# Adaptive-norm decoder layer: convolution, spatial gating, gated feed-forward, on prompt and samples

A Trainium2 kernel in Tile, and a series of changes to it. Each change is traced through the code, then its result is given.

The kernel streams weight blocks from DRAM through seven `raw` slots, splits those of class `Blk` into `hi` and `lo` float32r parts on the scalar and vector engines, and multiplies them with split activations as three matmuls per product. The list `steps` fixes the order of blocks; the main loop loads seven stream entries ahead, splits coming blocks, and runs each one, while `later` and `drain` slip queued work between matmuls. The tensor engine keeps written order throughout, and from the opening loads until `wA[3]` the scalar, vector and sync engines do too. The first `wA` blocks work on `x` before its root mean square is known: `sinkA` keeps the raw sums with the shift's product in columns `T` onward, `rescale` applies `S["rb1"]`, and a later sink finishes `part[m]`. Tiles share slots by tag, and a tile gets its slot at its first write.

## The inputs

The reference program's inputs, by name, type and shape:

~~~text
x_prompt: float32 [1, 256, 2048]
x_sample: float32 [8, 4, 2048]
state_conv: float32 [1, 8, 2, 1024]
c_prompt: float32 [1, 2048]
c_sample: float32 [8, 2048]
g_mix: float32 [1, 2048]
g_ffn: float32 [1, 2048]
w_ada: float32 [1, 2048, 12288]
b_ada: float32 [1, 12288]
w_in: float32 [1, 2048, 9216]
w_conv: float32 [1, 3, 1024]
g_v: float32 [1, 1024]
w_sg: float32 [1, 8, 128, 128]
b_sg: float32 [1, 8, 128]
w_pa: float32 [1, 1024, 2048]
w_pb: float32 [1, 1024, 2048]
w_out: float32 [1, 2048, 2048]
w_ffn_in: float32 [1, 2048, 11264]
w_ffn_out: float32 [1, 5632, 2048]
g_final: float32 [2048]
~~~

## The kernel

This version passes the check below.

~~~python
import contextlib
import numpy as np
import concourse.bass as bass
from concourse import mybir
F32 = mybir.dt.float32
F32R = mybir.dt.float32r
BF16 = mybir.dt.bfloat16
ALU = mybir.AluOpType
AF = mybir.ActivationFunctionType
P = 128
D = 2048
T = 288
TP = 256
TU = T + 10
NB = 8
NS = 4
NC = 9
DFF = 5632
SLOTS = 92
RAW = 7
SEG = 4
SPB = 4
GK = 0.7978845608028654
GC = 0.044715
EPS = 1e-6
C_BADA, C_GMIX, C_SEL, C_SELK, C_ID, C1_END = np.cumsum([0, 96, 16, 36, 18, 128]).tolist()
C_GFFN, C_GFIN, C_WCONV, C_STATE, C_MASK, C_MASKS, C2_END = np.cumsum([0, 16, 16, 24, 128, 128, 32]).tolist()
ADA_UNITS = [
    ("aA", (16, 16, 0, 0), 2, 4),
    ("aC", (18, 18, 2, 2), 3, 2),
    ("aD", (21, 21, 5, 5), 3, 2),
    ("aE", (24, 28, 8, 12), 4, 1),
    ("a2", (32, 36, 40, 44), 4, 1),
    ("a3", (48, 52, 56, 60), 4, 1),
    ("a4", (64, 68, 72, 76), 4, 1),
    ("a5", (80, 84, 88, 92), 4, 1),
]
TB = (0, 128, 160)
ROOTLESS = 32
LATER = 48
XCUT = (0, 2, 6, 10, 14, 16)
STREAMS = {
    "wA": (0, 2, 8),
    "wB": (2, 3, 4),
    "wX": (5, 3, 4),
    "wC": (2, 6, 2),
    "wD": (8, 8, 2),
    "pa": (0, 8, 2),
    "pb": (0, 8, 2),
    "wo": (0, 16, 1),
    "fk": (0, 4, 4),
    "fi": (0, 16, 1),
    "f0": (0, 11, 1),
    "f1": (11, 11, 1),
    "f2": (22, 11, 1),
    "f3": (33, 11, 1),
}
def decoder_kernel(tc, d):
    nc = tc.nc
    from contextlib import ExitStack
    with ExitStack() as es:
        def pool(name, bufs=1, **kw):
            return es.enter_context(tc.tile_pool(name=name, bufs=bufs, **kw))
        pc = pool("const")
        pw = pool("wstream")
        pslot = pool("slots", SLOTS)
        ptmp = pool("tmp", 5)
        pps = pool("psum", 4, space=bass.MemoryType.PSUM)
        with tc.manual_schedule(engines={nc.tensor.engine}):
            _body(tc, nc, d, pc, pw, pslot, ptmp, pps)
def _body(tc, nc, d, pc, pw, pslot, ptmp, pps):
    ids = [0]
    def nm(s):
        ids[0] += 1
        return f"{s}_{ids[0]}"
    def const(name, shape, dt=F32):
        return pc.tile(shape, dt, tag=name, name=name)
    def slot(dt=F32, shape=(P, T)):
        return pslot.tile(list(shape), dt, tag="s", name=nm("s"), padded_shape=[P, TU])
    def tmp(n=T):
        return ptmp.tile([P, n], F32, tag="t", name=nm("t"), padded_shape=[P, TU])
    def psmain():
        return pps.tile([P, 512], F32, tag="main", name=nm("pm"), bufs=4)
    def psmisc():
        return pps.tile([P, 512], F32, tag="misc", name=nm("px"), bufs=3)
    V, A, G, PE, SY = nc.vector, nc.scalar, nc.gpsimd, nc.tensor, nc.sync
    ct = const("ct", [P, 16, NC])
    A.dma_start(ct, d["c"])
    cp1 = const("cp1", [P, C1_END])
    A.dma_start(cp1, d["cpack1"])
    cp = const("cp", [P, C2_END])
    bada = cp1[:, C_BADA : C_BADA + 96]
    gmix = cp1[:, C_GMIX : C_GMIX + 16]
    gffn = cp[:, C_GFFN : C_GFFN + 16]
    gfin = cp[:, C_GFIN : C_GFIN + 16]
    wconv = cp[:, C_WCONV : C_WCONV + 24].rearrange("p (m k) -> p m k", k=3)
    state = cp[:, C_STATE : C_STATE + 128].rearrange("p (m b k) -> p m b k", m=8, k=2)
    ident = cp1[:, C_ID : C_ID + 128]
    mask = cp[:, C_MASK : C_MASK + 128]
    masks = cp[:, C_MASKS : C_MASKS + 32]
    sel = cp1[:, C_SEL : C_SEL + 36]
    selk = cp1[:, C_SELK : C_SELK + 18]
    x = const("x", [P, 16, T])
    def load_x(i):
        a, b = XCUT[i : i + 2]
        SY.dma_start(x[:, a:b, :], d["x"][:, a:b, :])
    ones = const("ones", [P, P])
    V.memset(ones, 1.0)
    mhalf = const("mhalf", [P, 16])
    V.memset(mhalf, -0.5)
    cs = const("cs", [P, 16, 32])
    V.memset(cs, 0.0)
    ctt = const("ctt", [P, 16, NC])
    A.activation(ctt, ct, AF.Tanh, scale=0.5)
    V.scalar_tensor_tensor(ctt, ctt, 1.0, ct, ALU.add, ALU.mult)
    V.tensor_scalar(cs[:, :, :NC], ctt, 0.5, None, ALU.mult)
    mod = const("mod", [P, 96, NC])
    gm1 = const("gm1", [P, 16, NC])
    gm2 = const("gm2", [P, 16, NC])
    zout = const("zout", [P, 8, 18])
    class SquareSum:
        def __init__(self):
            self.acc, self.last = None, None
        def add(self, a):
            q = tmp() if self.last is not None else ptmp.tile([P, T], F32, tag="acc", name=nm("acc"), bufs=1)
            A.activation(q, a, AF.Square)
            if self.last is not None:
                if self.acc is None:
                    self.acc = self.last
                else:
                    V.tensor_tensor(self.acc, self.acc, self.last, ALU.add)
            self.last = q
    def token_rstd(ss, n, half=False, gaps=None):
        got = {}
        steps = [lambda: sums(got, ss, 0), lambda: sums(got, ss, 3), lambda: roots(got, n, half)]
        for f, gap in zip(steps, gaps or (0, 0, 0)):
            if gaps:
                later(f, gap)
            else:
                f()
        return got
    def sums(got, ss, c):
        if c == 0:
            got["ps"] = psmisc()
        square_sum(got["ps"], ss.last if c else ss.acc, c, True, True)
    def square_sum(ps, a, c, first, last):
        for tb, o in enumerate(TB):
            PE.matmul(
                ps[:, c + tb : c + tb + 1],
                a[:, o : o + 128],
                ones[:, 0:1],
                start=first,
                stop=last,
                skip_group_check=True,
            )
    def roots(got, n, half, both=True):
        ps = got["ps"]
        r = got["r"] = ptmp.tile([P, 3], F32, tag="r", name=nm("r"), bufs=2)
        e = ptmp.tile([P, 3], F32, tag="e", name=nm("e"), bufs=2)
        V.tensor_scalar(e, ps[:, 0:3], 1.0 / n, EPS, ALU.mult, ALU.add)
        if both:
            V.scalar_tensor_tensor(e, ps[:, 3:6], 1.0 / n, e, ALU.mult, ALU.add)
        G.tensor_tensor(r, e, mhalf[:, 0:3], ALU.pow)
        if half:
            V.tensor_scalar(r, r, 0.5, None, ALU.mult)
    def rstd_bcast(got):
        r = got["r"]
        ps = psmisc()
        for tb in range(3):
            a = 0 if tb < 2 else 96
            PE.matmul(
                ps[:, TB[tb] + a : TB[tb] + 128],
                r[a:, tb : tb + 1].to_broadcast([P - a, P]),
                ident[a:, a:],
                start=True,
                stop=True,
            )
        return ps[:, :T]
    def triple(out, w, a, first, last):
        (wh, wl), (ah, al) = w, a
        PE.matmul(out, wh, ah, start=first, stop=False)
        PE.matmul(out, wh, al, start=False, stop=False)
        lh = PE.matmul(out, wl, ah, start=False, stop=last)
        since[0] += 1
        return lh
    pending, since = [], [0]
    def later(f, gap=0):
        if not pending:
            since[0] = 0
        pending.append((f, gap))
    def drain(force=False):
        while pending and (force or since[0] >= pending[0][1]):
            since[0] = 0
            pending.pop(0)[0]()
    def sam(ap):
        return ap.rearrange("p (b s) -> p b s", s=NS)
    def bc4(ap):
        return ap.unsqueeze(2).to_broadcast([P, NB, NS])
    def split(a, n=T):
        hi = slot(F32R, (P, n))
        A.copy(hi, a)
        lo = slot(F32R, (P, n))
        V.tensor_tensor(lo, a, hi.bitcast(F32), ALU.subtract)
        return hi, lo
    def normed(kt, rb):
        t = slot()
        V.tensor_tensor(t, x[:, kt, :], rb, ALU.mult)
        return t
    def modulate(ks, get, gm, sh0, out):
        hs, his = {}, {}
        def affine(k, t):
            h = tmp()
            hi = slot(F32R)
            A.activation(
                h[:, :TP], t[:, :TP], AF.Identity, bias=mod[:, sh0 + k, 0:1], scale=gm[:, k, 0:1]
            )
            V.tensor_tensor(sam(h[:, TP:]), sam(t[:, TP:]), bc4(gm[:, k, 1:]), ALU.mult)
            V.tensor_tensor(sam(h[:, TP:]), sam(h[:, TP:]), bc4(mod[:, sh0 + k, 1:]), ALU.add)
            A.copy(hi, h)
            hs[k], his[k] = h, hi
        def finish_(k):
            lo = slot(F32R)
            V.tensor_tensor(lo, hs[k], his[k].bitcast(F32), ALU.subtract)
            out[k] = (his[k], lo)
        ts = {}
        n = len(ks)
        for i in range(n + 2):
            if i < n:
                ts[i] = get(ks[i])
            if 1 <= i <= n:
                affine(ks[i - 1], ts.pop(i - 1))
            if i >= 2:
                finish_(ks[i - 2])
    def residual(m, ps, gt0):
        t = tmp()
        V.tensor_tensor(sam(t[:, TP:]), sam(ps[:, TP:T]), bc4(mod[:, gt0 + m, 1:]), ALU.mult)
        V.scalar_tensor_tensor(x[:, m, :TP], ps[:, :TP], mod[:, gt0 + m, 0:1], x[:, m, :TP], ALU.mult, ALU.add)
        V.tensor_tensor(x[:, m, TP:], t[:, TP:], x[:, m, TP:], ALU.add)
    def gelu2(a):
        q = tmp()
        A.activation(q, a, AF.Square)
        V.tensor_scalar(q, q, GC, 1.0, ALU.mult, ALU.add)
        V.tensor_tensor(q, q, a, ALU.mult)
        A.activation(q, q, AF.Tanh, scale=GK)
        V.scalar_tensor_tensor(a, q, 1.0, a, ALU.add, ALU.mult)
    class Step:
        defer = False
        raw = None
        parts = None
    class Ada(Step):
        cur = {}
        def __init__(self, unit, blk):
            self.name, self.fb, self.nq, self.nk = unit
            self.blk = blk
        def load(self):
            self.ks = 2 if self.fb[0] == self.fb[1] else 1
            n = self.nk * 512 * self.nq // self.ks
            self.raw = pw.tile([P, n], F32, tag="raw", name=nm("raw"), bufs=RAW, padded_shape=[P, 2048])
            w = 1024 if self.name == "aA" else n
            for o in range(0, n, w):
                SY.dma_start(self.raw[:, o : o + w], d[self.name][self.blk][:, o : o + w])
        def split(self):
            pass
        half = None
        def run(self):
            w, ks = self.nq * 128, self.ks
            if self.blk == 0:
                Ada.cur[self.name] = pps.tile([P, 512], F32, tag="ada", name=nm("ada"), bufs=1)
            acc = Ada.cur[self.name]
            for k in range(self.nk // ks):
                if self.half and 2 * k * ks == self.nk:
                    self.half()
                for j in range(4):
                    kt = self.blk * self.nk + k * ks + j % ks
                    o = (k * 4 + j) * w
                    PE.matmul(
                        acc[32 * j : 32 * j + 32, :w],
                        cs[:, kt, :],
                        self.raw[:, o : o + w],
                        start=(kt < ks),
                        stop=(kt >= 16 - ks),
                        tile_position=(0, 32 * j),
                        skip_group_check=True,
                    )
            if (self.blk + 1) * self.nk == 16 and not self.defer:
                self.tail()
        def tail(self, gap=3, scaled=None, copied=None):
            w, ks, acc = self.nq * 128, self.ks, Ada.cur[self.name]
            ev = ptmp.tile([P, 512], F32, tag="ev", name=nm("ev"), bufs=1)
            A.copy(ev[:, :w], acc[:, :w])
            if copied:
                warm(2)
                copied()
            def rest():
                ps = psmisc()
                sl, ng = (sel, 4) if ks == 1 else (selk, 2)
                c = ng * NC
                for q in range(self.nq):
                    PE.matmul(ps[:, c * q : c * q + c], ev[:, 128 * q : 128 * q + 128], sl, start=True, stop=True)
                pv = ps[:, : c * self.nq].rearrange("p (q j i) -> p q j i", j=ng, i=NC)
                for j in range(ng):
                    f, nq = self.fb[j * ks], self.nq
                    V.tensor_tensor(
                        mod[:, f : f + nq, :],
                        pv[:, :, j, :],
                        bada[:, f : f + nq].unsqueeze(2).to_broadcast([P, nq, NC]),
                        ALU.add,
                    )
                    if scaled and j == 0:
                        scaled()
            if gap:
                later(rest, gap)
            else:
                rest()
    class Blk(Step):
        def __init__(self, name, idx, rhs, sink):
            self.name, self.idx, self.rhs, self.sink = name, idx, rhs, sink
            self.k0, self.nk, self.nm = STREAMS[name]
        def load(self, a0=0, a1=None):
            n = self.nk * self.nm * 128
            self.raw = self.raw or pw.tile([P, n], F32, tag="raw", name=nm("raw"), bufs=RAW, padded_shape=[P, 2048])
            for a in range(a0, a1 or n, self.cut or n):
                e = min(n, a + (self.cut or n))
                SY.dma_start(self.raw[:, a:e], d[self.name][self.idx][:, a:e])
        cut, width, outer, pace = None, T, False, None
        def split(self, most=99):
            n = self.nk * self.nm
            nseg = -(-n // SEG)
            per = -(-n // nseg)
            self.parts = self.parts or []
            for s in range(len(self.parts), n, per):
                if most == 0:
                    return
                most -= 1
                e = min(n, s + per)
                w = (e - s) * 128
                hi = pw.tile([P, w], F32R, tag="hi", name=nm("hi"), bufs=SPB, padded_shape=[P, SEG * 128])
                A.copy(hi, self.raw[:, s * 128 : e * 128])
                lo = pw.tile([P, w], F32R, tag="lo", name=nm("lo"), bufs=SPB, padded_shape=[P, SEG * 128])
                V.tensor_tensor(lo, self.raw[:, s * 128 : e * 128], hi.bitcast(F32), ALU.subtract)
                for i in range(e - s):
                    self.parts.append((hi[:, i * 128 : i * 128 + 128], lo[:, i * 128 : i * 128 + 128]))
        def run(self):
            if self.outer:
                return self.run_outer()
            for j in range(self.nm):
                ps = psmain()
                for k in range(self.nk):
                    triple(
                        ps[:, : self.width], self.parts[j * self.nk + k], self.rhs(self.k0 + k), k == 0, k == self.nk - 1
                    )
                    if k < self.nk - 1:
                        drain()
                self.sink(self.idx * self.nm + j, ps)
                if self.pace:
                    self.pace(j)
                drain()
        def run_outer(self):
            pss = [psmain() for _ in range(self.nm)]
            h = self.nk // 2
            for k0 in (0, h):
                for j, ps in enumerate(pss):
                    for k in range(k0, k0 + h):
                        triple(ps[:, :T], self.parts[j * self.nk + k], self.rhs(self.k0 + k), k == 0, k == self.nk - 1)
            for j, ps in enumerate(pss):
                self.sink(self.idx * self.nm + j, ps)
            drain()
    class KBlk(Blk):
        def run(self):
            if self.idx == 0:
                S["kps"] = [psmain() if j else psmisc() for j in range(self.nm)]
            nb = 16 // self.nk
            for k in range(self.nk):
                ah, al = self.rhs(self.idx * self.nk + k)
                first, last = self.idx + k == 0, self.idx == nb - 1 and k == self.nk - 1
                for j in range(self.nm):
                    ps = S["kps"][j]
                    self.last = triple(ps[:, :TU], self.parts[k * self.nm + j], (ah, al), first, last)
                    if not last:
                        drain()
            if self.idx == nb - 1:
                drain(True)
                for j, ps in enumerate(S.pop("kps")):
                    self.sink(j, ps)
    class Do(Step):
        def __init__(self, f, gap=0):
            self.f, self.gap = f, gap
        def load(self):
            pass
        split = load
        def run(self):
            self.f()
    units = {u[0]: u for u in ADA_UNITS}
    def ada(name):
        u = units[name]
        return [Ada(u, b) for b in range(16 // u[3])]
    S = {}
    wb = const("wb", [P, 288], BF16)
    G.memset(wb, 1.0)
    idle = psmain()
    def warm(n):
        for _ in range(n):
            PE.matmul(idle[:, :T], wb[:, :P], wb, start=True, stop=True)
    def squares1():
        qa, qb = (pw.tile([P, 2048], F32, tag="raw", name=nm("q"), bufs=RAW) for _ in range(2))
        for q in (qa, qb):
            G.memset(q[:, 7 * T : 7 * T + 1], 0.0)
        def part_of(q, o, n):
            return q[:, o * T : (o + n) * T].rearrange("p (k t) -> p k t", t=T)
        q1, q0, q2, q4 = part_of(qa, 0, 4), part_of(qa, 4, 2), part_of(qb, 0, 4), part_of(qb, 4, 2)
        def square(q, i):
            return lambda: A.activation(q, x[:, XCUT[i] : XCUT[i + 1], :], AF.Square)
        def add(o, q):
            return lambda: V.tensor_tensor(o, o, q, ALU.add)
        S["sq"] = [q1[:, i] for i in range(4)] + [q4[:, i] for i in range(2)]
        return {
            (0, 5): square(q0, 0),
            (1, 1): square(q1, 1),
            (1, 3): add(q1[:, 0:2], q0),
            (1, 4): square(q2, 2),
            (1, 6): add(q1, q2),
            (2, 1): square(q2, 3),
            (2, 3): lambda: (square(q4, 4)(), add(q1, q2)()),
        }
    def sums1():
        got = S["r1"] = {"ps": psmisc()}
        qs = S.pop("sq")
        for i, q in enumerate(qs):
            for tb, o in enumerate(TB):
                PE.matmul(
                    got["ps"][:, tb : tb + 1],
                    q[:, o : o + 128],
                    ones[:, 0:1],
                    start=i + tb == 0,
                    stop=False,
                    skip_group_check=True,
                )
        roots(got, D, False, False)
    def norm1():
        ps = rstd_bcast(S["r1"])
        S["rb1"] = ptmp.tile([P, T], F32, tag="rb", name=nm("rb"), bufs=1)
        A.copy(S["rb1"], ps)
        mk_h1(0, 2, False).run()
    h1, xe = {}, {}
    def mk_xe():
        end = tmp(2 * (TU - TP)).rearrange("p (k t) -> p k t", k=2)
        V.memset(end[:, :, T + NC - TP :], 0.0)
        def scaled(k):
            hi = slot(F32R, (P, TU))
            A.activation(hi[:, :TP], x[:, k, :TP], AF.Copy, scale=gm1[:, k, 0:1])
            lo = slot(F32R, (P, TU))
            xe[k] = (hi, lo)
        def ends(k):
            V.tensor_tensor(sam(end[:, k, : T - TP]), sam(x[:, k, TP:]), bc4(gm1[:, k, 1:]), ALU.mult)
            V.tensor_copy(end[:, k, T - TP : T - TP + NC], mod[:, k, :])
            V.tensor_copy(xe[k][0][:, TP:], end[:, k, :])
        def rest(k):
            hi, lo = xe[k]
            V.scalar_tensor_tensor(
                lo[:, :TP], x[:, k, :TP], gm1[:, k, 0:1], hi[:, :TP].bitcast(F32), ALU.mult, ALU.subtract
            )
            V.tensor_tensor(lo[:, TP:], end[:, k, :], hi[:, TP:].bitcast(F32), ALU.subtract)
        def weights(n):
            wA[0].split(n)
        aA[3].tail(0, lambda: gm_of(0, 2), lambda: weights(1))
        for f in (scaled, ends):
            f(0)
        rest(0)
        scaled(1)
        ends(1)
        rest(1)
        weights(1)
    def gm_of(k0, k1):
        V.scalar_tensor_tensor(
            gm1[:, k0:k1, :],
            mod[:, 16 + k0 : 16 + k1, :],
            1.0,
            gmix[:, k0:k1].unsqueeze(2).to_broadcast([P, k1 - k0, NC]),
            ALU.add,
            ALU.mult,
        )
    def mk_h1(k0, k1, gm=True):
        def f():
            if gm:
                gm_of(k0, k1)
            modulate(range(k0, k1), lambda k: normed(k, S["rb1"]), gm1, 0, h1)
        return Do(f)
    part, raws = {}, {}
    def sinkA(m, ps):
        t = slot(shape=(P, TU) if m < ROOTLESS else (P, T))
        part[m] = t[:, :T]
        w = T
        if m < ROOTLESS:
            raws[m], w = t, TU
        if m % 2:
            A.copy(t[:, :w], ps[:, :w])
        else:
            V.tensor_copy(t[:, :w], ps[:, :w])
    def rescale(m0, m1):
        def f():
            for m in range(m0, m1):
                t = raws[m]
                G.tensor_tensor(t[:, :T], t[:, :T], S["rb1"], ALU.mult)
                G.tensor_tensor(sam(t[:, TP:T]), sam(t[:, TP:T]), bc4(t[:, T + 1 : T + NC]), ALU.add)
        return Do(f, None)
    def sinkC(m, ps):
        if m not in raws:
            return sinkB(m, ps)
        t = raws.pop(m)
        V.scalar_tensor_tensor(t[:, :TP], ps[:, :TP], t[:, T : T + 1], t[:, :TP], ALU.add, ALU.add)
        V.tensor_tensor(t[:, TP:T], ps[:, TP:T], t[:, TP:T], ALU.add)
    def sinkB(m, ps):
        V.tensor_tensor(part[m], ps[:, :T], part[m], ALU.add)
    ya, yb, u2 = {}, {}, {}
    vn, wsg = {}, {}
    def sinkD(m, ps):
        a = part[m]
        V.tensor_tensor(a, ps[:, :T], a, ALU.add)
        if 32 <= m < 40:
            gelu2(a)
            if m == 32:
                S["accv"] = SquareSum()
            S["accv"].add(a)
        elif 24 <= m < 32:
            gelu2(a)
            u2[m - 24] = a
        elif m >= 40:
            A.activation(a, a, AF.Tanh, scale=0.5)
        elif m >= 16:
            mix_conv(m - 16)
    def mix_conv(j):
        b, c, hc = part.pop(j), part.pop(8 + j), part.pop(16 + j)
        z = tmp()
        V.tensor_tensor(z, c, hc, ALU.mult)
        V.tensor_copy(zout[:, j, 0:2], z[:, TP - 2 : TP])
        V.tensor_copy(zout[:, j, 2:].rearrange("p (b k) -> p b k", k=2), sam(z[:, TP:])[:, :, 2:])
        zs = ptmp.tile([P, NB, 6], F32, tag="zs", name=nm("zs"), bufs=2)
        V.tensor_copy(zs[:, :, 0:2], state[:, j])
        V.tensor_copy(zs[:, :, 2:], sam(z[:, TP:]))
        o = tmp()
        w = [wconv[:, j, k : k + 1] for k in range(3)]
        V.tensor_scalar(o[:, :TP], z[:, :TP], w[2], None, ALU.mult)
        V.scalar_tensor_tensor(o[:, 1:TP], z[:, : TP - 1], w[1], o[:, 1:TP], ALU.mult, ALU.add)
        V.scalar_tensor_tensor(o[:, 2:TP], z[:, : TP - 2], w[0], o[:, 2:TP], ALU.mult, ALU.add)
        os = sam(o[:, TP:])
        V.tensor_scalar(os, zs[:, :, 2:], w[2], None, ALU.mult)
        V.scalar_tensor_tensor(os, zs[:, :, 1:5], w[1], os, ALU.mult, ALU.add)
        V.scalar_tensor_tensor(os, zs[:, :, 0:4], w[0], os, ALU.mult, ALU.add)
        V.tensor_tensor(o, o, b, ALU.mult)
        ya[j] = split(o)
        if j == 7:
            SY.dma_start(d["o_z"], zout)
    def v_stats():
        S["rv"] = token_rstd(S["accv"], 4096, True, (1, 1, 0))
        S["gv"] = []
        for i in range(4):
            t = slot(shape=(P, 256))
            SY.dma_start(t, d["gv"][:, 256 * i : 256 * i + 256])
            S["gv"].append(t)
    def v_transpose():
        def one(i, tb):
            def f():
                rv = S["rv"]["r"]
                o = 96 if tb == 2 else 0
                ps = psmisc()
                for q in range(2):
                    a = part[32 + 2 * i + q]
                    PE.transpose(ps[:, 128 * q : 128 * q + 128], a[:, TB[tb] : TB[tb] + 128], ident)
                t = slot(shape=(P, 256))
                V.scalar_tensor_tensor(
                    t[o:], ps[o:, :256], rv[o:, tb : tb + 1], S["gv"][i][o:], ALU.mult, ALU.mult
                )
                vn[tb, i] = t
                if tb == 1:
                    SY.dma_start(d["o_vp"][:, 256 * i : 256 * i + 256], t)
                if tb == 2:
                    SY.dma_start(d["o_vs"][:, 256 * i : 256 * i + 256], t[96:])
                    for q in range(2):
                        part.pop(32 + 2 * i + q)
            return f
        for i in range(4):
            for tb in range(3):
                later(one(i, tb), 2)
    def sg_load():
        for i in range(4):
            t = slot(shape=(P, 256))
            SY.dma_start(t, d["wsg"][:, 256 * i : 256 * i + 256])
            tv = t.rearrange("p (g t) -> p g t", g=2)
            G.tensor_tensor(tv, tv, mask.unsqueeze(1).to_broadcast([P, 2, P]), ALU.mult)
            b = slot(shape=(P, 256))
            SY.dma_start(b, d["bsg"][:, 256 * i : 256 * i + 256])
            wsg[i] = (tv, b.rearrange("p (g t) -> p g t", g=2))
        t = slot(shape=(P, 256))[96:]
        SY.dma_start(t, d["wsgs"])
        tv = t.rearrange("p (g t) -> p g t", g=8)
        G.tensor_tensor(tv, tv, masks[96:].unsqueeze(1).to_broadcast([32, 8, 32]), ALU.mult)
        wsg["s"] = tv
    def spatial(g):
        def f():
            i, q = g // 2, g % 2
            sl = slice(128 * q, 128 * q + 128)
            w, b = wsg[i]
            ps = psmisc()
            PE.matmul(ps[:, 0:128], vn[0, i][:, sl], w[:, q, :], start=True, stop=True)
            PE.matmul(ps[:, 128:256], vn[1, i][:, sl], w[:, q, :], start=True, stop=True)
            PE.matmul(ps[:, 256:288], vn[2, i][96:, sl], wsg["s"][:, g, :], start=True, stop=True)
            t = tmp()
            V.tensor_tensor(
                t[:, :TP].rearrange("p (n t) -> p n t", n=2),
                ps[:, :TP].rearrange("p (n t) -> p n t", n=2),
                b[:, q, :].unsqueeze(1).to_broadcast([P, 2, P]),
                ALU.add,
            )
            V.tensor_tensor(
                sam(t[:, TP:]), sam(ps[:, TP:T]), b[:, q, :NS].unsqueeze(1).to_broadcast([P, NB, NS]), ALU.add
            )
            V.scalar_tensor_tensor(t, t, 0.5, u2[g], ALU.mult, ALU.mult)
            yb[g] = split(t)
            part.pop(24 + g)
            if q:
                wsg.pop(i)
                for tb in range(3):
                    vn.pop((tb, i))
        return Do(f)
    m1, mg = {}, {}
    def sink_pa(m, ps):
        a = part.pop(40 + m)
        V.scalar_tensor_tensor(a, a, 1.0, ps[:, :T], ALU.add, ALU.mult)
        m1[m] = a
    def sink_pb(m, ps):
        b = part.pop(56 + m)
        V.scalar_tensor_tensor(b, b, 1.0, ps[:, :T], ALU.add, ALU.mult)
        a = m1.pop(m)
        V.tensor_tensor(a, a, b, ALU.add)
        mg[m] = split(a)
    def half_gt():
        V.tensor_scalar(mod[:, 32:48, :], mod[:, 32:48, :], 0.5, None, ALU.mult)
    def sink_wo(m, ps):
        residual(m, ps, 32)
        if m == 0:
            S["acc2"] = SquareSum()
        S["acc2"].add(x[:, m, :])
        if m == 8:
            V.scalar_tensor_tensor(
                gm2, mod[:, 64:80, :], 1.0, gffn.unsqueeze(2).to_broadcast([P, 16, NC]), ALU.add, ALU.mult
            )
        for k in range(2 * m - 16, 2 * m - 14) if m >= 8 else ():
            a = tmp(TU)
            A.activation(a[:, :TP], x[:, k, :TP], AF.Copy, scale=gm2[:, k, 0:1])
            G.tensor_tensor(sam(a[:, TP:T]), sam(x[:, k, TP:]), bc4(gm2[:, k, 1:]), ALU.mult)
            G.tensor_copy(a[:, T : T + NC], mod[:, 48 + k, :])
            G.memset(a[:, T + NC :], 0.0)
            xg[k] = split(a, TU)
    h2, xg = {}, {}
    def rstd2():
        S["r2"] = token_rstd(S["acc2"], D, gaps=(6, 3, 0))
    def norm2():
        ps = rstd_bcast(S["r2"])
        S["rb2"] = ptmp.tile([P, T], F32, tag="rb", name=nm("rb"), bufs=1)
        A.copy(S["rb2"], ps)
    def mk_h2(k0, k1):
        def f():
            modulate(range(k0, k1), lambda k: normed(k, S["rb2"]), gm2, 48, h2)
        return Do(f)
    act = {}
    def sink_fi(i, ps):
        f, up = i // 2, i % 2
        if not up:
            S["gate"] = ps
            return
        pg = S.pop("gate")
        t = tmp()
        A.activation(t, pg[:, :T], AF.Tanh, scale=0.5)
        V.scalar_tensor_tensor(t, t, 1.0, pg[:, :T], ALU.add, ALU.mult)
        V.scalar_tensor_tensor(t, t, 0.5, ps[:, :T], ALU.mult, ALU.mult)
        act[f] = split(t)
    def sink_fk(i, ps):
        w = ptmp.tile([P, NC], F32, tag="w9", name=nm("w9"), bufs=2)
        A.copy(w, ps[:, T : T + NC])
        t = slot()
        V.tensor_tensor(t, ps[:, :T], S["rb2"], ALU.mult)
        V.tensor_scalar(t[:, :TP], t[:, :TP], w[:, 0:1], None, ALU.add)
        V.tensor_tensor(sam(t[:, TP:]), sam(t[:, TP:]), bc4(w[:, 1:]), ALU.add)
        sink_fi(i, t)
    def sink_fo(q):
        def f(m, ps):
            residual(m, ps, 80)
            if q == 3:
                if m == 0:
                    S["acc3"] = SquareSum()
                S["acc3"].add(x[:, m, :])
                A.activation(x[:, m, :], x[:, m, :], AF.Copy, scale=gfin[:, m : m + 1])
        return f
    def finish():
        rb = rstd_bcast(token_rstd(S["acc3"], D))
        cuts = (0, 1, 2, 4, 6, 8, 10, 12, 14, 16)
        for i, j in zip(cuts, cuts[1:]):
            v = x[:, i:j, :]
            V.tensor_tensor(v, v, rb.unsqueeze(1).to_broadcast([P, j - i, T]), ALU.mult)
            SY.dma_start(d["o_y"][:, i:j, :], v)
    rh1 = h1.__getitem__
    def at(main, plan):
        out, n = [], 0
        for s in main:
            out.append(s)
            if isinstance(s, Blk):
                n += 1
                out += plan.pop(n, [])
        assert not plan
        return out
    aA, aC, aD, aE = ada("aA"), ada("aC"), ada("aD"), ada("aE")
    aA[3].defer = True
    wA = [Blk("wA", i, (xe if i < ROOTLESS // 8 else h1).__getitem__, sinkA) for i in range(9)]
    wB = [Blk("wB", i, rh1, lambda m, ps: sinkB(LATER + m, ps)) for i in range((72 - LATER) // 4)]
    wX = [Blk("wX", i, rh1, lambda m, ps: sinkB(LATER + m, ps)) for i in range((72 - LATER) // 4)]
    wC = [Blk("wC", i, rh1, sinkC) for i in range(LATER // 2)]
    for b in wA[: ROOTLESS // 8]:
        b.width = TU
    wA[0].cut, wA[1].cut, wA[2].cut, wA[3].cut = 512, 1024, 1024, 1024
    def paced(i):
        def f(j):
            if j % 2 == 0:
                wA[i if j < 4 else i + 1].split(1)
            if (i, j) in S["paced"]:
                S["paced"].pop((i, j))()
        return f
    for i in range(4):
        wA[i].pace = paced(i)
    steps = [Do(lambda: warm(36)), aA[0], Do(lambda: warm(10)), aA[1], Do(lambda: warm(14)), aA[2], Do(lambda: warm(16)), aA[3]]
    steps += [Do(mk_xe), Do(lambda: warm(10))]
    def root():
        later(sums1, 10)
        later(norm1, 6)
    plan = {2: [Do(root, None)], 6: aC[:4], 8: aC[4:] + [mk_h1(2, 5)]}
    for i in range(4):
        plan[5 + i] = [rescale(8 * i, 8 * i + 8)] + plan.get(5 + i, [])
    steps += at(wA, plan)
    steps += at(wB, {2: aD[:4], 4: aD[4:] + [mk_h1(5, 8)]})
    steps += at(wX + wC, {3: aE[:4], 8: aE[4:8], 13: aE[8:12], 18: aE[12:] + [mk_h1(8, 12), mk_h1(12, 16)]})
    def wD(m0, m1):
        return [Blk("wD", i, rh1, sinkD) for i in range(m0 // 2, m1 // 2)]
    first = wD(32, 40)
    first[0].outer = True
    steps2 = first + wD(24, 26) + [Do(v_stats)] + wD(26, 32)
    for j in range(0, 8, 2):
        steps2 += wD(j, j + 2) + wD(8 + j, 10 + j) + wD(16 + j, 18 + j)
    steps2 += wD(40, 44) + [Do(v_transpose)] + wD(44, 72) + [Do(sg_load)]
    sp = {2 + i // 2 + i % 2 * 0: [] for i in range(8)}
    for g in range(8):
        sp[2 + g // 2].append(spatial(g))
    steps2 += at([Blk("pa", i, ya.__getitem__, sink_pa) for i in range(8)], sp)
    steps2 += [Blk("pb", i, yb.__getitem__, sink_pb) for i in range(8)]
    steps2 += [Blk("wo", i, mg.__getitem__, sink_wo) for i in range(16)]
    a2, a3, a4, a5 = ada("a2"), ada("a3"), ada("a4"), ada("a5")
    visits = [a2[:4], a2[4:8], a2[8:12], a2[12:] + [Do(half_gt)]]
    visits += [a3[:4], a3[4:8], a3[8:12], a3[12:], a4[:4], a4[4:8], a4[8:12], a4[12:]]
    steps += at(steps2, dict(zip((2, 7, 12, 17, 22, 26, 30, 34, 39, 44, 49, 54), visits)))
    steps.append(Do(rstd2))
    def ffin(q):
        fi = [Blk("fi", i - 4, h2.__getitem__, lambda j, ps: sink_fi(j + 4, ps)) for i in range(max(4, 22 * q), 22 * q + 22)]
        return fi
    def ffout(q):
        return [Blk(f"f{q}", i, act.__getitem__, sink_fo(q)) for i in range(16)]
    fk = [KBlk("fk", i, xg.__getitem__, sink_fk) for i in range(4)]
    nxt = ffin(1)
    steps += [fk[0], Do(norm2, 6), mk_h2(0, 6), fk[1], mk_h2(6, 11), fk[2], mk_h2(11, 16), fk[3]]
    steps += at(ffin(0) + nxt[:2], {2: a5[:4], 6: a5[4:8], 10: a5[8:12], 14: a5[12:]})
    for q in range(3):
        steps += ffout(q) + nxt[2:]
        nxt = ffin(q + 2) if q < 2 else []
        steps += nxt[:2]
    steps += ffout(3) + [Do(finish, None)]
    AHEAD = RAW
    n = len(steps)
    stream = [s for s in steps if not isinstance(s, Do)]
    pos = {id(s): i for i, s in enumerate(stream)}
    head = contextlib.ExitStack()
    head.enter_context(tc.manual_schedule(engines={A.engine, V.engine, SY.engine}))
    for s in stream[:4]:
        s.load()
    stream[4].load(0, 512)
    load_x(0)
    stream[4].load(512)
    S["paced"] = squares1()
    stream[5].load()
    load_x(1)
    load_x(2)
    stream[6].load()
    load_x(3)
    load_x(4)
    SY.dma_start(cp, d["cpack2"])
    blks = [s for s in stream if isinstance(s, Blk)]
    nxt, cur = 0, 0
    for s in steps:
        if s is wA[3]:
            head.close()
        if isinstance(s, Do):
            if pending and s.gap is not None:
                later(s.run, s.gap)
            else:
                s.run()
            continue
        i = pos[id(s)]
        if i + AHEAD < len(stream):
            stream[i + AHEAD].load()
        while (
            nxt < len(blks)
            and blks[nxt].raw is not None
            and nxt <= cur + 1
            and (blks[nxt] is s or not (blks[nxt].pace or getattr(s, "pace", None)))
        ):
            if not blks[nxt].pace:
                blks[nxt].split()
            nxt += 1
        s.run()
        if isinstance(s, Blk):
            cur += 1
def _pack(w, k0, nk, nmt):
    c = w.shape[1]
    b = w[k0 * P : (k0 + nk) * P].reshape(nk, P, c // (nmt * P), nmt, P)
    return np.ascontiguousarray(b.transpose(2, 1, 3, 0, 4)).reshape(c // (nmt * P), P, nmt * nk * P)
def _feat(v):
    return np.ascontiguousarray(v.reshape(-1, P).T)
def kernel(**inputs):
    import concourse.bacc as _bacc
    import concourse.tile as _tile
    from concourse.bass_utils import run_bass_kernel_spmd as _run
    a = {k: np.asarray(v) for k, v in inputs.items()}
    arr = {}
    xall = np.concatenate([a["x_prompt"][0], a["x_sample"].reshape(NB * NS, D)], 0)
    arr["x"] = np.ascontiguousarray(xall.reshape(T, 16, P).transpose(2, 1, 0))
    call = np.concatenate([a["c_prompt"], a["c_sample"]], 0)
    arr["c"] = np.ascontiguousarray(call.reshape(NC, 16, P).transpose(2, 1, 0))
    wsg = a["w_sg"][0]
    tt = np.arange(P)
    mask = (tt[:, None] <= tt[None, :]).astype(np.float32)
    r = np.arange(32)
    masks = np.zeros((P, 32), np.float32)
    masks[96:] = (r[:, None] // NS == r[None, :] // NS) & (r[:, None] <= r[None, :])
    sel = np.zeros((P, 36), np.float32)
    selk = np.zeros((P, 18), np.float32)
    for j in range(4):
        for i in range(NC):
            sel[32 * j + i, NC * j + i] = 1
            selk[32 * j + i, NC * (j // 2) + i] = 1
    arr["cpack1"] = np.ascontiguousarray(np.concatenate([_feat(a["b_ada"][0]), _feat(a["g_mix"][0]), sel, selk, np.eye(P, dtype=np.float32)], 1))
    arr["cpack2"] = np.ascontiguousarray(
        np.concatenate(
            [
                _feat(a["g_ffn"][0]),
                _feat(a["g_final"]),
                a["w_conv"][0].reshape(3, 8, P).transpose(2, 1, 0).reshape(P, 24),
                a["state_conv"][0].reshape(NB, 2, 8, P).transpose(3, 2, 0, 1).reshape(P, 128),
                mask,
                masks,
            ],
            1,
        )
    )
    arr["gv"] = np.ascontiguousarray(np.broadcast_to(a["g_v"][0][None], (P, 1024)))
    arr["bsg"] = np.ascontiguousarray(np.broadcast_to(a["b_sg"][0].reshape(1, 1024), (P, 1024)))
    arr["wsg"] = np.ascontiguousarray(wsg.transpose(2, 0, 1)).reshape(P, 1024)
    ws4 = wsg[:, :NS, :NS].transpose(2, 0, 1)
    arr["wsgs"] = np.ascontiguousarray(np.tile(ws4, (NB, 1, NB))).reshape(32, 256)
    wada = a["w_ada"][0]
    for name, fb, nq, nk in ADA_UNITS:
        w = nq * P
        cols = [wada[:, f * P : f * P + w].reshape(16, P, w) for f in fb]
        if fb[0] == fb[1]:
            s = np.stack([c[j % 2 :: 2] for j, c in enumerate(cols)], 2)
            nk //= 2
        else:
            s = np.stack(cols, 2)
        nb = s.shape[0] // nk
        s = s.reshape(nb, nk, P, 4 * w).transpose(0, 2, 1, 3)
        arr[name] = np.ascontiguousarray(s).reshape(nb, P, nk * 4 * w)
    src = {
        "wA": a["w_in"][0],
        "wB": a["w_in"][0][:, LATER * P :],
        "wX": a["w_in"][0][:, LATER * P :],
        "wC": a["w_in"][0][:, : LATER * P],
        "wD": a["w_in"][0],
        "pa": a["w_pa"][0],
        "pb": a["w_pb"][0],
        "wo": a["w_out"][0],
    }
    wfi = a["w_ffn_in"][0].reshape(D, 2, DFF // P, P)
    src["fi"] = np.ascontiguousarray(wfi.transpose(0, 2, 1, 3)).reshape(D, 2 * DFF)
    for q in range(4):
        src[f"f{q}"] = a["w_ffn_out"][0]
    fk = src["fi"][:, : 4 * P].reshape(4, 4, P, 4 * P).transpose(0, 2, 1, 3)
    arr["fk"] = np.ascontiguousarray(fk).reshape(4, P, 16 * P)
    src["fi"] = src["fi"][:, 4 * P :]
    for name, (k0, nk, nmt) in STREAMS.items():
        if name != "fk":
            arr[name] = _pack(src[name], k0, nk, nmt)
    outs = {"o_y": (P, 16, T), "o_z": (P, 8, 18), "o_vp": (P, 1024), "o_vs": (32, 1024)}
    nc = _bacc.Bacc("TRN2", target_bir_lowering=False, num_devices=1, dynamic_dma_scratch_size=1024)
    d = {}
    for k, v in arr.items():
        d[k] = nc.dram_tensor(f"in_{k}", v.shape, mybir.dt.from_np(v.dtype), kind="ExternalInput").ap()
    for k, s in outs.items():
        d[k] = nc.dram_tensor(k, s, F32, kind="ExternalOutput").ap()
    with _tile.TileContext(nc) as tc:
        decoder_kernel(tc, d)
    res = _run(nc, [{f"in_{k}": v for k, v in arr.items()}], core_ids=[0]).results[0]
    y = res["o_y"].reshape(P, 16, T).transpose(2, 1, 0).reshape(T, D)
    z = res["o_z"].reshape(P, 8, 18).transpose(2, 1, 0).reshape(18, 1024)
    return (
        np.ascontiguousarray(y[:TP]).reshape(1, TP, D),
        np.ascontiguousarray(y[TP:]).reshape(NB, NS, D),
        np.ascontiguousarray(z[:2]).reshape(1, 1, 2, 1024),
        np.ascontiguousarray(z[2:]).reshape(1, NB, 2, 1024),
        np.ascontiguousarray(res["o_vp"]).reshape(1, 1, P, 8, P),
        np.ascontiguousarray(res["o_vs"]).reshape(1, NB, NS, 8, P),
    )
~~~

## The check

Each version is built for the chip and then run in the instruction-level simulator with its race detector on. The run must end, and the outputs must be finite and agree with the reference within bounds. A version can fail by a data race (a PSUM bank conflict among them), a semaphore race, a deadlock, NaN or inf, wrong values, a read of memory that it has not written, or a refusal by the build. The simulator fills memory that was never written with NaN and refuses most reads of bytes that still belong to an earlier tile. Tile gives a tile its slot at its first write; tiles of one tag take their slots in the order in which the code first writes them, while other ready work may be reordered; a deadlock over slots is found when the kernel is built.

## Change 1, to the kernel above

~~~diff
--- before.py
+++ after.py
@@ -402,12 +402,11 @@
         for _ in range(n):
             PE.matmul(idle[:, :T], wb[:, :P], wb, start=True, stop=True)
     def squares1():
-        qa, qb = (pw.tile([P, 2048], F32, tag="raw", name=nm("q"), bufs=RAW) for _ in range(2))
-        for q in (qa, qb):
-            G.memset(q[:, 7 * T : 7 * T + 1], 0.0)
+        qs = [pw.tile([P, 2048], F32, tag="raw", name=nm("q"), bufs=RAW) for _ in range(4)]
         def part_of(q, o, n):
             return q[:, o * T : (o + n) * T].rearrange("p (k t) -> p k t", t=T)
-        q1, q0, q2, q4 = part_of(qa, 0, 4), part_of(qa, 4, 2), part_of(qb, 0, 4), part_of(qb, 4, 2)
+        q0, q4 = part_of(qs[3], 2, 2), part_of(qs[3], 0, 2)
+        q1, q2, q3 = (part_of(q, 0, 4) for q in qs[:3])
         def square(q, i):
             return lambda: A.activation(q, x[:, XCUT[i] : XCUT[i + 1], :], AF.Square)
         def add(o, q):
~~~

The change gives `squares1` four `raw` tiles in place of two, drops the `G.memset` calls that wrote to them first, and places the squares differently within them. Two things are to be checked: whether a `raw` slot can come free for each of these tiles at its first write in the paced order, and whether every block of `S["sq"]` is written before `sums1` reads it.

`RAW = 7`, and the opening's loads first write seven `raw` tiles: `aA[0]` to `aA[3]` and `wA[0]` to `wA[2]`. The loop then loads `wA[3]`, `wA[4]`, `wA[5]` and two `aC` blocks before `wA[0]` runs; they take the slots of the four `aA` tiles and of `wA[0]`, whose last split is paced at j = 2. The first write to any `qs` tile is `(0, 5): square(q0, 0)`, and by then `wA[1]` to `wA[5]` and two `aC` blocks fill the seven slots. `wA[1]` is split at (0, 4), (0, 6), (1, 0) and (1, 2). `A` is under `manual_schedule`, so the copy of (0, 6) stands behind the square. The square waits for a slot, and `wA[1]` cannot give one up without that copy. Later blocks' `hi` tiles come after it in tag order, and `PE` reaches `aC` only after `wA[5]`. The circle is closed.

`S["sq"]` is written at (1, 1) and (2, 3), with the adds between. `sums1`, gap 10 at two triples per column, drains after j = 4 of `wA[2]`. That order is right but is never reached.

Verdict: it deadlocks.

Result: the version deadlocked.

~~~text
DeadlockException: Deadlock detected!
Tile zs_924_4832 (needed by I-4833, InstTensorCopy from kernel.py::537) is waiting for a slot of tag 'zs' of pool 'tmp' (bufs=2); all of that tag's slots are held by zs_877_4560, zs_883_4605.
Tile q_10_118 (needed by I-362, InstActivation from kernel.py::411) is waiting for a slot of tag 'raw' of pool 'wstream' (bufs=7); all of that tag's slots are held by raw_11_119, raw_12_124, raw_13_166, raw_15_188, raw_16_212, raw_17_238, raw_29_294.
If the tiles on a line above must be live at the same time, raise bufs= for their tag or give some of them another tag.
  line 903, in kernel: with _tile.TileContext(nc) as tc:
~~~

## Change 2, to the kernel above

~~~diff
--- before.py
+++ after.py
@@ -499,16 +499,11 @@
     def rescale(m0, m1):
         def f():
             for m in range(m0, m1):
-                t = raws[m]
+                t = raws.pop(m)
                 G.tensor_tensor(t[:, :T], t[:, :T], S["rb1"], ALU.mult)
-                G.tensor_tensor(sam(t[:, TP:T]), sam(t[:, TP:T]), bc4(t[:, T + 1 : T + NC]), ALU.add)
+                A.activation(t[:, :TP], t[:, :TP], AF.Identity, bias=t[:, T : T + 1])
+                V.tensor_tensor(sam(t[:, TP:T]), sam(t[:, TP:T]), bc4(t[:, T + 1 : T + NC]), ALU.add)
         return Do(f, None)
-    def sinkC(m, ps):
-        if m not in raws:
-            return sinkB(m, ps)
-        t = raws.pop(m)
-        V.scalar_tensor_tensor(t[:, :TP], ps[:, :TP], t[:, T : T + 1], t[:, :TP], ALU.add, ALU.add)
-        V.tensor_tensor(t[:, TP:T], ps[:, TP:T], t[:, TP:T], ALU.add)
     def sinkB(m, ps):
         V.tensor_tensor(part[m], ps[:, :T], part[m], ALU.add)
     ya, yb, u2 = {}, {}, {}
@@ -713,7 +708,7 @@
     wA = [Blk("wA", i, (xe if i < ROOTLESS // 8 else h1).__getitem__, sinkA) for i in range(9)]
     wB = [Blk("wB", i, rh1, lambda m, ps: sinkB(LATER + m, ps)) for i in range((72 - LATER) // 4)]
     wX = [Blk("wX", i, rh1, lambda m, ps: sinkB(LATER + m, ps)) for i in range((72 - LATER) // 4)]
-    wC = [Blk("wC", i, rh1, sinkC) for i in range(LATER // 2)]
+    wC = [Blk("wC", i, rh1, sinkB) for i in range(LATER // 2)]
     for b in wA[: ROOTLESS // 8]:
         b.width = TU
     wA[0].cut, wA[1].cut, wA[2].cut, wA[3].cut = 512, 1024, 1024, 1024
@@ -807,7 +802,7 @@
             nxt < len(blks)
             and blks[nxt].raw is not None
             and nxt <= cur + 1
-            and (blks[nxt] is s or not (blks[nxt].pace or getattr(s, "pace", None)))
+            and not (blks[nxt].pace and blks[nxt] is not s)
         ):
             if not blks[nxt].pace:
                 blks[nxt].split()
~~~

The change moves the prompt bias add from `sinkC` into `rescale`, routes `wC` through `sinkB`, and rewrites the condition under which the main loop splits `blks[nxt]`. Two things are to be checked: whether `part[m]` holds the rescaled sum plus bias when `sinkB` adds to it, and whether the `hi` and `lo` slots can serve the splits of `wA[3]` and `wA[4]` in written order.

`part[m]` is `t[:, :T]`. `rescale` multiplies those columns on `G`, adds `t[:, T : T + 1]` to the first `TP` on `A`, and adds the sample bias on `V`. `rescale(8 * i, 8 * i + 8)` runs straight after `wA[4 + i]`, and `wC` follows all of `wA`, `wB` and `wX`, so `sinkB` adds to a finished sum. This place holds.

`SPB = 4` gives four `hi` slots, and each `wA` block has four segments, one per two columns j. Segments 0 and 1 of `wA[3]` are split at (2, 4) and (2, 6), segments 2 and 3 at (3, 0) and (3, 2). When `s` is `wA[3]`, `nxt` reaches 4, which equals `cur + 1`; `wA[4]` has no `pace`, so the new condition is true and `blks[nxt].split()` writes all four segments of `wA[4]` before `wA[3].run()`. They fill the four slots as columns 4 to 7 of `wA[2]` and columns 0 to 3 of `wA[3]` release theirs. Segment 2 of `wA[3]` then waits for one. The slots of `wA[4]` are freed by `wA[4].run()`, which `PE` keeps behind `wA[3]`, and column 4 of `wA[3]` needs segment 2. That is a deadlock.

Verdict: it deadlocks.

Result: the version deadlocked.

~~~text
DeadlockException: Deadlock detected!
Tile zs_922_4832 (needed by I-4833, InstTensorCopy from kernel.py::533) is waiting for a slot of tag 'zs' of pool 'tmp' (bufs=2); all of that tag's slots are held by zs_875_4560, zs_881_4605.
Tile hi_126_649 (needed by I-650, InstTensorCopy from kernel.py::338) is waiting for a slot of tag 'hi' of pool 'wstream' (bufs=4); all of that tag's slots are held by hi_116_624, hi_118_628, hi_120_632, hi_122_636.
Tile raw_144_720 (needed by I-721, InstDMACopy from kernel.py::324) is waiting for a slot of tag 'raw' of pool 'wstream' (bufs=7); all of that tag's slots are held by raw_115_622, raw_11_166, raw_14_212, raw_15_238, raw_27_294, raw_52_385, raw_77_479.
If the tiles on a line above must be live at the same time, raise bufs= for their tag or give some of them another tag.
[cut]
~~~

## Change 3, to the kernel above

~~~diff
--- before.py
+++ after.py
@@ -499,16 +499,11 @@
     def rescale(m0, m1):
         def f():
             for m in range(m0, m1):
-                t = raws[m]
+                t = raws.pop(m)
                 G.tensor_tensor(t[:, :T], t[:, :T], S["rb1"], ALU.mult)
-                G.tensor_tensor(sam(t[:, TP:T]), sam(t[:, TP:T]), bc4(t[:, T + 1 : T + NC]), ALU.add)
+                A.activation(t[:, :TP], t[:, :TP], AF.Identity, bias=t[:, T : T + 1])
+                V.tensor_tensor(sam(t[:, TP:T]), sam(t[:, TP:T]), bc4(t[:, T + 1 : T + NC]), ALU.add)
         return Do(f, None)
-    def sinkC(m, ps):
-        if m not in raws:
-            return sinkB(m, ps)
-        t = raws.pop(m)
-        V.scalar_tensor_tensor(t[:, :TP], ps[:, :TP], t[:, T : T + 1], t[:, :TP], ALU.add, ALU.add)
-        V.tensor_tensor(t[:, TP:T], ps[:, TP:T], t[:, TP:T], ALU.add)
     def sinkB(m, ps):
         V.tensor_tensor(part[m], ps[:, :T], part[m], ALU.add)
     ya, yb, u2 = {}, {}, {}
@@ -713,7 +708,7 @@
     wA = [Blk("wA", i, (xe if i < ROOTLESS // 8 else h1).__getitem__, sinkA) for i in range(9)]
     wB = [Blk("wB", i, rh1, lambda m, ps: sinkB(LATER + m, ps)) for i in range((72 - LATER) // 4)]
     wX = [Blk("wX", i, rh1, lambda m, ps: sinkB(LATER + m, ps)) for i in range((72 - LATER) // 4)]
-    wC = [Blk("wC", i, rh1, sinkC) for i in range(LATER // 2)]
+    wC = [Blk("wC", i, rh1, sinkB) for i in range(LATER // 2)]
     for b in wA[: ROOTLESS // 8]:
         b.width = TU
     wA[0].cut, wA[1].cut, wA[2].cut, wA[3].cut = 512, 1024, 1024, 1024
~~~

The change adds the prompt bias inside `rescale` with an `A.activation`, moves the sample bias add to the vector engine, removes `sinkC`, and gives `wC` the sink `sinkB`. Two things are to be checked: whether columns `T` to `T + NC` of `t` hold the unscaled bias when `rescale` reads them, and whether `rescale` precedes every `sinkB` addition to the same `part[m]`.

`sinkA` copies `ps[:, :TU]`, 298 columns, into `t` for `m` below 32. In `mk_xe` columns `T` to `T + NC` of `xe` are `mod[:, k, :]`, so those columns of `t` are the weights times the shift, free of the root. `G.tensor_tensor(t[:, :T], t[:, :T], S["rb1"], ALU.mult)` stops at column 288 and leaves 288 to 296 alone. The activation adds its `bias` to `scale * in`, as the Trainium skill's page "ScalarE: Activation LUTs" states; no scale is given here, and `V` adds columns 289 to 296 to the samples. Both adds read columns of `t` that the multiply writes, so tracked dependencies order each of them behind it, and the bias read is unscaled.

`norm1` drains at the end of `wA[2]`, so `S["rb1"]` exists. `rescale(8 * i, 8 * i + 8)` has gap `None` and runs right after `wA[4 + i]`, four blocks after the sums were stored. `sinkB` reaches `part[m]` for `m` below 32 only through `wC`, whose 24 blocks follow every `wA`, `wB` and `wX`; the other two use `LATER + m`, 48 and up. The prompt columns become rescaled sum, plus bias, plus the new product.

Verdict: it passes the check.

Result: the version passed the check.

## Change 4, on top of change 3

~~~diff
--- before.py
+++ after.py
@@ -1,4 +1,3 @@
-import contextlib
 import numpy as np
 import concourse.bass as bass
 from concourse import mybir
@@ -284,13 +283,10 @@
                     )
             if (self.blk + 1) * self.nk == 16 and not self.defer:
                 self.tail()
-        def tail(self, gap=3, scaled=None, copied=None):
+        def tail(self, gap=3):
             w, ks, acc = self.nq * 128, self.ks, Ada.cur[self.name]
             ev = ptmp.tile([P, 512], F32, tag="ev", name=nm("ev"), bufs=1)
             A.copy(ev[:, :w], acc[:, :w])
-            if copied:
-                warm(2)
-                copied()
             def rest():
                 ps = psmisc()
                 sl, ng = (sel, 4) if ks == 1 else (selk, 2)
@@ -306,8 +302,6 @@
                         bada[:, f : f + nq].unsqueeze(2).to_broadcast([P, nq, NC]),
                         ALU.add,
                     )
-                    if scaled and j == 0:
-                        scaled()
             if gap:
                 later(rest, gap)
             else:
@@ -443,33 +437,18 @@
         mk_h1(0, 2, False).run()
     h1, xe = {}, {}
     def mk_xe():
-        end = tmp(2 * (TU - TP)).rearrange("p (k t) -> p k t", k=2)
-        V.memset(end[:, :, T + NC - TP :], 0.0)
-        def scaled(k):
+        gm_of(0, 2)
+        for k in range(2):
+            a = tmp(TU)
             hi = slot(F32R, (P, TU))
-            A.activation(hi[:, :TP], x[:, k, :TP], AF.Copy, scale=gm1[:, k, 0:1])
+            V.memset(a[:, T + NC :], 0.0)
+            A.activation(a[:, :TP], x[:, k, :TP], AF.Copy, scale=gm1[:, k, 0:1])
+            V.tensor_tensor(sam(a[:, TP:T]), sam(x[:, k, TP:]), bc4(gm1[:, k, 1:]), ALU.mult)
+            V.tensor_copy(a[:, T : T + NC], mod[:, k, :])
+            A.copy(hi, a)
             lo = slot(F32R, (P, TU))
+            V.tensor_tensor(lo, a, hi.bitcast(F32), ALU.subtract)
             xe[k] = (hi, lo)
-        def ends(k):
-            V.tensor_tensor(sam(end[:, k, : T - TP]), sam(x[:, k, TP:]), bc4(gm1[:, k, 1:]), ALU.mult)
-            V.tensor_copy(end[:, k, T - TP : T - TP + NC], mod[:, k, :])
-            V.tensor_copy(xe[k][0][:, TP:], end[:, k, :])
-        def rest(k):
-            hi, lo = xe[k]
-            V.scalar_tensor_tensor(
-                lo[:, :TP], x[:, k, :TP], gm1[:, k, 0:1], hi[:, :TP].bitcast(F32), ALU.mult, ALU.subtract
-            )
-            V.tensor_tensor(lo[:, TP:], end[:, k, :], hi[:, TP:].bitcast(F32), ALU.subtract)
-        def weights(n):
-            wA[0].split(n)
-        aA[3].tail(0, lambda: gm_of(0, 2), lambda: weights(1))
-        for f in (scaled, ends):
-            f(0)
-        rest(0)
-        scaled(1)
-        ends(1)
-        rest(1)
-        weights(1)
     def gm_of(k0, k1):
         V.scalar_tensor_tensor(
             gm1[:, k0:k1, :],
@@ -711,20 +690,11 @@
     wC = [Blk("wC", i, rh1, sinkB) for i in range(LATER // 2)]
     for b in wA[: ROOTLESS // 8]:
         b.width = TU
-    wA[0].cut, wA[1].cut, wA[2].cut, wA[3].cut = 512, 1024, 1024, 1024
-    def paced(i):
-        def f(j):
-            if j % 2 == 0:
-                wA[i if j < 4 else i + 1].split(1)
-            if (i, j) in S["paced"]:
-                S["paced"].pop((i, j))()
-        return f
-    for i in range(4):
-        wA[i].pace = paced(i)
+    wA[0].cut, wA[1].cut, wA[2].cut = 512, 1024, 1024
     steps = [Do(lambda: warm(36)), aA[0], Do(lambda: warm(10)), aA[1], Do(lambda: warm(14)), aA[2], Do(lambda: warm(16)), aA[3]]
-    steps += [Do(mk_xe), Do(lambda: warm(10))]
+    steps += [Do(lambda: warm(2)), Do(lambda: aA[3].tail(0)), Do(mk_xe), Do(lambda: warm(12))]
     def root():
-        later(sums1, 10)
+        later(sums1, 8)
         later(norm1, 6)
     plan = {2: [Do(root, None)], 6: aC[:4], 8: aC[4:] + [mk_h1(2, 5)]}
     for i in range(4):
@@ -769,26 +739,21 @@
     n = len(steps)
     stream = [s for s in steps if not isinstance(s, Do)]
     pos = {id(s): i for i, s in enumerate(stream)}
-    head = contextlib.ExitStack()
-    head.enter_context(tc.manual_schedule(engines={A.engine, V.engine, SY.engine}))
     for s in stream[:4]:
         s.load()
-    stream[4].load(0, 512)
     load_x(0)
-    stream[4].load(512)
-    S["paced"] = squares1()
-    stream[5].load()
+    for s in stream[4:6]:
+        s.load()
     load_x(1)
     load_x(2)
     stream[6].load()
     load_x(3)
     load_x(4)
+    squares1()
     SY.dma_start(cp, d["cpack2"])
     blks = [s for s in stream if isinstance(s, Blk)]
     nxt, cur = 0, 0
     for s in steps:
-        if s is wA[3]:
-            head.close()
         if isinstance(s, Do):
             if pending and s.gap is not None:
                 later(s.run, s.gap)
@@ -802,10 +767,9 @@
             nxt < len(blks)
             and blks[nxt].raw is not None
             and nxt <= cur + 1
-            and (blks[nxt] is s or not (blks[nxt].pace or getattr(s, "pace", None)))
+            and not (blks[nxt].defer and blks[nxt] is not s)
         ):
-            if not blks[nxt].pace:
-                blks[nxt].split()
+            blks[nxt].split()
             nxt += 1
         s.run()
         if isinstance(s, Blk):
~~~

The change removes the pacing of `wA` and the manual schedule of the opening, simplifies `mk_xe` and `tail`, and calls `squares1()` after the loads of `x`. Two things are to be checked: whether every block of `S["sq"]` is written before `sums1` reads it, and whether `qa` and `qb` can take `raw` slots after `stream[6].load()` without blocking the later loads.

`squares1` still returns a dictionary of lambdas: `square` and `add` give functions, and no activation is issued while it runs. In the version it starts from, `paced` called them from `S["paced"]`. Here the line is a bare `squares1()`, the dictionary is dropped, and `paced` is gone. The only write to `qa` or `qb` is the `G.memset` of column `7 * T`, which is 2016. `S["sq"]` lists columns 0 to 1151 of `qa` and 1152 to 1727 of `qb`. `sums1` is drained inside `wA[2]` and its first matmul reads columns 0 to 127 of `qa`, which no line has written for that tile.

The seven loads through `stream[6].load()` fill the seven `raw` slots, so `qa` takes the slot of `aA[0]` once that block has run, and `qb` that of `aA[1]`; `wA[3]` and `wA[4]` follow into the other two, and nothing blocks. But `aA[0]` filled all 2048 columns, so the bytes read still belong to that earlier tile and the read is refused. On a chip the sum would be taken over ada weights.

Verdict: it reads memory that it has not written, or goes out of bounds.

Result: the version read memory that it had not written, or went out of bounds.

~~~text
RuntimeError: Attempt to read data for sbuf tensor q_9_123 (id: 26) accessed memory that's potentially conflicting with
  - raw_2_95 (line 257, 
~~~

## Change 5, to the kernel above

~~~diff
--- before.py
+++ after.py
@@ -713,7 +713,7 @@
     wA = [Blk("wA", i, (xe if i < ROOTLESS // 8 else h1).__getitem__, sinkA) for i in range(9)]
     wB = [Blk("wB", i, rh1, lambda m, ps: sinkB(LATER + m, ps)) for i in range((72 - LATER) // 4)]
     wX = [Blk("wX", i, rh1, lambda m, ps: sinkB(LATER + m, ps)) for i in range((72 - LATER) // 4)]
-    wC = [Blk("wC", i, rh1, sinkC) for i in range(LATER // 2)]
+    wC = [Blk("wC", i, rh1, sinkB) for i in range(LATER // 2)]
     for b in wA[: ROOTLESS // 8]:
         b.width = TU
     wA[0].cut, wA[1].cut, wA[2].cut, wA[3].cut = 512, 1024, 1024, 1024
~~~

The change gives the `wC` blocks the sink `sinkB` in place of `sinkC` and leaves `rescale` as it is. Two things are to be checked: whether the first `TP` columns of `part[m]` receive the bias column `t[:, T : T + 1]` for `m` below `ROOTLESS`, and whether the slots of tiles held in `raws` are released in time for later `slot()` tiles.

For `m` below 32, `t` comes from `sinkA` with the shift's product in columns `T` to `T + NC`; column `T` is the prompt's, because `xe` carries `mod[:, k, 0]` there. `rescale` multiplies `t[:, :T]` by `S["rb1"]` and then adds `t[:, T + 1 : T + NC]` to columns `TP` to `T`, the samples. It never reads column `T`. The line that does is in `sinkC`, `ps[:, :TP], t[:, T : T + 1], t[:, :TP]`, and no block calls `sinkC` any more. `sinkB` adds `ps[:, :T]` alone. So the 256 prompt columns of `part[0]` to `part[31]` lack the shift's product over feature tiles 0 and 1.

`raws` now keeps its 32 entries, but a tile's release follows its last access, and nothing reads `raws` after `rescale`; the tiles go when `mix_conv` and `spatial` have used `part`. That place holds.

Parts 8 to 23 form the prompt's `z`, and parts 0 to 31 feed `ya` and `yb`. `o_z` is wrong for the prompt, and so is `o_y` for its rows, while sample columns have their bias and `part[32]` upward never needed it.

Verdict: it gives wrong values.

Result: the version gave wrong values.

~~~text
output 0 (1, 256, 2048): relative error 1.295e-01 (under 2e-2 is asked for); farthest at (0, 194, 1685): -39.57429122924805 for -25.756633758544922
output 1 (8, 4, 2048): relative error 1.530e-06 (under 2e-2 is asked for); farthest at (6, 2, 504): 52.75012969970703 for 52.74996566772461
output 2 (1, 1, 2, 1024): relative error 1.297e-01 (under 2e-2 is asked for); farthest at (0, 0, 0, 888): -5.429934978485107 for -6.435464859008789
output 3 (1, 8, 2, 1024): relative error 6.775e-07 (under 2e-2 is asked for); farthest at (0, 7, 1, 512): 7.810096263885498 for 7.810105800628662
output 4 (1, 1, 128, 8, 128): relative error 9.876e-07 (under 2e-2 is asked for); farthest at (0, 0, 46, 1, 15): 35.762672424316406 for 35.762760162353516
[cut]
~~~
